# A change to a kernel

A Trainium2 kernel in Tile. Each change is traced through the code before it is run; then its result is given, and at the end why.

## The inputs

From the reference program:

~~~python
D_MODEL = 1024
BATCH = 1
SEQ = 256
DEPTH = 2
CHUNK = 64
HEAD_DIM = 64
EPS = 1e-6
ATTN_HEADS = 8
ATTN_WIDTH = ATTN_HEADS * HEAD_DIM
LEFT_CHUNKS = 8
BAND_CHUNKS = LEFT_CHUNKS + 1
BAND_LEN = BAND_CHUNKS * CHUNK
MAX_REL = 128
REL_TABLE = MAX_REL + CHUNK
SSM_WIDTH = D_MODEL // 4
SSM_GROUP = 16
SSM_GROUPS = SSM_WIDTH // SSM_GROUP
SSM_STATE = 64
DT_MIN = 1e-3
DT_MAX = 1e-1
RET_HEADS = 4
RET_WIDTH = RET_HEADS * HEAD_DIM
ROPE_BASE = 10000.0
MIX_WIDTH = ATTN_WIDTH + SSM_WIDTH + RET_WIDTH
IN_WIDTH = 3 * ATTN_WIDTH + SSM_WIDTH + 4 * RET_WIDTH
N_GROUPS = 4
EXPERTS_PER_GROUP = 8
N_EXPERTS = N_GROUPS * EXPERTS_PER_GROUP
TOP_K = 2
EXPERT_FF = 256
kernel_name = "hybrid_streaming_encoder_hmoe"
~~~

The reference program's inputs, by name, type and shape:

~~~text
x: float32 [1, 256, 1024]
c: float32 [1, 1024]
norm1_g: float32 [2, 1024]
norm2_g: float32 [2, 1024]
w_ada: float32 [2, 1024, 6144]
b_ada: float32 [2, 6144]
w_in: float32 [2, 1024, 2816]
attn_rel_bias: float32 [2, 8, 192]
ssm_a_re: float32 [2, 16, 64]
ssm_a_im: float32 [2, 16, 64]
ssm_log_dt: float32 [2, 16]
ssm_b_re: float32 [2, 16, 64, 16]
ssm_b_im: float32 [2, 16, 64, 16]
ssm_c_re: float32 [2, 16, 16, 64]
ssm_c_im: float32 [2, 16, 16, 64]
ssm_d: float32 [2, 256]
ssm_w_glu: float32 [2, 256, 256]
ssm_b_glu: float32 [2, 256]
ret_gn_g: float32 [2, 256]
w_out: float32 [2, 1024, 1024]
moe_w_group: float32 [2, 1024, 4]
moe_b_group: float32 [2, 4]
moe_w_expert: float32 [2, 1024, 32]
moe_b_expert: float32 [2, 32]
moe_w_gate: float32 [2, 32, 1024, 256]
moe_w_up: float32 [2, 32, 1024, 256]
moe_w_down: float32 [2, 32, 256, 1024]
final_g: float32 [1024]
~~~

## The kernel

This version passes the check below. Parts that the changes do not touch are left out, as marked.

~~~python
import collections
import contextlib
import numpy as np
import concourse.bacc as bacc
import concourse.bass as bass
import concourse.tile as tile
from concourse import mybir
from concourse.bass_utils import run_bass_kernel_spmd
F32 = mybir.dt.float32
F32R = mybir.dt.float32r
BF16 = mybir.dt.bfloat16
I32 = mybir.dt.int32
# ... lines 13 to 15 left out
L = 2
# ... lines 17 to 39 left out
def body(tc, I, O):
    nc = tc.nc
    V, G, A, PE, SP = nc.vector, nc.gpsimd, nc.scalar, nc.tensor, nc.sync
    with tc.tile_pool(name="cp", bufs=1) as cp, tc.tile_pool(name="ring", bufs=NW) as ring, \
            tc.tile_pool(name="pp", bufs=2, space=bass.MemoryType.PSUM) as pp:
# ... lines 45 to 60 left out
        def sb(shape, tag, dt=F32):
            name, a, b = now
            return (a if tag in FIRST[name] else b).tile(shape, dt, name=nm(tag), tag=tag, bufs=BUFS[name].get(tag, 1))
        def tagged(tag):
            return lambda shape, dt=F32: sb(shape, tag, dt)
        b4, b2, y2, b1_ = (tagged(t) for t in ("b4", "b2", "y2", "b1"))
# ... lines 67 to 70 left out
        def ps(tag):
            return pp.tile([128, 512], F32, name=nm(tag), tag=tag, bufs=2)
# ... lines 73 to 82 left out
        def load_wout(l, j):
            t = ring.tile([128, 2048], F32, name=nm("w"), tag="w")
            SP.dma_start(t.rearrange("p (k n) -> p k n", k=2),
                         I["w_out"][l, j * 256:(j + 1) * 256].rearrange("(k p) n -> p k n", p=128))
            return t
        turn = [0]
        def wslot():
            i = turn[0] % (NW + NW2 + NW3)
            turn[0] += 1
# ... lines 92 to 96 left out
        def load_gu(l, e, h):
            t = wslot()
            src = I["wgu"][l, e, h] if isinstance(e, int) else I["wgu"][l, bass.ds(e, 1), h].rearrange("o p n -> (o p) n")
            SP.dma_start(t, src)
            return t.rearrange("p (k n) -> p k n", k=4)
        def load_wd(l, e):
            t = wslot().rearrange("p (f n) -> p f n", f=2)
            src = I["moe_w_down"][l, e] if isinstance(e, int) else \
                I["moe_w_down"][l, bass.ds(e, 1)].rearrange("o r n -> (o r) n")
            SP.dma_start(t, src.rearrange("(f p) n -> p f n", p=128))
            return t.rearrange("p f (h n) -> p f h n", h=2)
        def part_gu(l, e, k):
            t = y2([128, 512])
            o = k % 4 * 512
            A.dma_start(t, I["wgu"][l, e, k // 4][:, o:o + 512])
            return t
        def part_wd(l, e, f, h):
            t = y2([128, 512])
            A.dma_start(t, I["moe_w_down"][l, e, f * 128:(f + 1) * 128, h * 512:(h + 1) * 512])
            return t
        cst = cp.tile([128, NCST], F32, name="cst")
        A.dma_start(cst, I["cst"])
        ada0 = [load_ada(0, 0, k) for k in range(8)]
        x = cp.tile([128, 2, 1024], F32, name="x")
        A.dma_start(x, I["x"].rearrange("o (t p) d -> p (o t) d", p=128))
        par, prb = {}, {}
        def load_par(l, eng):
            par[l] = sb([128, NPAR], "par")
            eng.dma_start(par[l], I["par"][l])
        def load_prb(l, eng):
            prb[l] = cp.tile([128, NPRB], F32, name=f"prb{l}", tag="prb")
            eng.dma_start(prb[l], I["prb"][l])
# ... lines 129 to 131 left out
        def Pm(l, n):
            if n in PRB:
                return prb[l][:, PRB[n][0]:PRB[n][1]]
            if n in PAR:
                return par[l][:, PAR[n][0]:PAR[n][1]]
            w = (CST[n][1] - CST[n][0]) // L
            return cst[:, CST[n][0] + l * w:CST[n][0] + (l + 1) * w]
        ident = C("ident")
        mhalf = cp.tile([128, 4], F32, name="mhalf")
        G.memset(mhalf, -0.5)
        ones_bf = cp.tile([128, 128], BF16, name="ones_bf")
        G.memset(ones_bf, 1.0)
# ... lines 144 to 146 left out
        A.activation(th, C("c"), AF.Tanh, scale=0.5)
        c1 = cp.tile([128, 8], F32, name="cc1")
        V.scalar_tensor_tensor(c1, th, 1.0, C("c"), op0=ALU.add, op1=ALU.mult)
        V.tensor_scalar(c1, c1, 0.5, None, op0=ALU.mult)
# ... lines 151 to 155 left out
        def ada(l, g, wt):
            acc = ps("ac")
# ... lines 158 to 161 left out
        def ada_slot(l, j):
            g, k = 1 + j // 8, j % 8
            if k == 0:
                ada_acc[l, g] = ps("ac")
            acc = ada_acc[l, g]
            w = ahead.pop((l, "ada", j), None) or load_ada(l, g, k)
# ... lines 168 to 170 left out
        def ada_row(acc):
            row = y2([128, 512])
            A.activation(row, acc, AF.Copy)
            return row
        def ada_finish(l, g, row):
            tp = ps("tr")
            for f in range(4):
                PE.transpose(tp[:, f * 128:(f + 1) * 128], row[:, f * 128:(f + 1) * 128], ident)
            V.tensor_tensor(modT[l][:, g * 16:(g + 1) * 16].rearrange("p (t f) -> p t f", t=4),
                            tp.rearrange("p (f t r) -> p t f r", f=4, t=4)[:, :, :, 0],
                            Pm(l, "bada")[:, g * 16:(g + 1) * 16].rearrange("p (t f) -> p t f", t=4), op=ALU.add)
        def mod(l, i):
            return modT[l][:, i * 8:(i + 1) * 8]
        def gate_row(l, i, dst, h):
            along(mod(l, i), dst, h)
        def along(v, dst, h):
            p = ps("tr")
# ... lines 188 to 190 left out
            A.activation(dst[:, h * 512:(h + 1) * 512], p, AF.Copy)
        def rsqrt(v, w, tag):
            y = sb([128, w], tag + "y")
            G.tensor_tensor(y, v, mhalf[:, :w], op=ALU.pow)
# ... lines 195 to 212 left out
        def rms(dst):
            r = rms_scale(dst[:, 0, 0:512])
            V.tensor_scalar(dst[:, 0], x[:, 0], r[:, 0:1], None, op0=ALU.mult)
            A.activation(dst[:, 1], x[:, 1], AF.Copy, scale=r[:, 1:2])
        def round_(dst, src, scale):
            MAGIC = 12582912.0
            V.tensor_scalar(dst, src, scale, MAGIC, op0=ALU.mult, op1=ALU.add)
            V.tensor_scalar(dst, dst, -MAGIC, None, op0=ALU.add)
# ... lines 221 to 253 left out
        def mod2pi(dst, src, n):
            round_(n, src, 1.0 / TWO_PI)
            V.scalar_tensor_tensor(dst, n, -C1, src, op0=ALU.mult, op1=ALU.add)
            V.scalar_tensor_tensor(dst, n, -C2, dst, op0=ALU.mult, op1=ALU.add)
            V.scalar_tensor_tensor(dst, n, -C3, dst, op0=ALU.mult, op1=ALU.add)
            V.tensor_scalar(dst, dst, PI, -PI, op0=ALU.min, op1=ALU.max)
        def sincos(sn, cs, ang, half, neg=False):
            A.activation(sn, ang, AF.Sin, scale=(-1.0 if neg else 1.0))
            A.activation(half, ang, AF.Sin, scale=0.5)
# ... lines 263 to 271 left out
        def s5_prep():
            ldt = C("ldt")
            _, dt = expm1(ldt, 16, "e1")
            live = sb([128, 16], "live")
# ... lines 276 to 278 left out
            V.tensor_tensor(zr, C("are"), dt, op=ALU.mult)
# ... lines 280 to 297 left out
            V.tensor_tensor(m2, C("are"), C("are"), op=ALU.mult)
# ... lines 299 to 302 left out
            V.tensor_tensor(t, nr, C("are"), op=ALU.mult)
# ... lines 304 to 306 left out
            V.tensor_tensor(t, ni, C("are"), op=ALU.mult)
            V.tensor_tensor(t2, nr, C("aim"), op=ALU.mult)
            V.tensor_tensor(t, t, t2, op=ALU.subtract)
# ... lines 310 to 316 left out
            for src, tc_, ts_ in ((ph, fine_c, fine_s), (ph16, crs_c, crs_s)):
                ang = b1_([128, 16, 16])
                red = b1_([128, 16, 16])
                nn = b1_([128, 16, 16])
# ... lines 321 to 323 left out
        def s5_layer_prep(l):
            bt = []
            bre = Pm(l, "bre").rearrange("p (t c) -> p t c", t=8)
            bim = Pm(l, "bim").rearrange("p (t c) -> p t c", t=8)
            cr = co_re[:, l * 8:(l + 1) * 8].unsqueeze(2).to_broadcast([128, 8, 32])
            ci = co_im[:, l * 8:(l + 1) * 8].unsqueeze(2).to_broadcast([128, 8, 32])
            for q in range(2):
                b1 = b1_([128, 8, 32])
                b2 = b1_([128, 8, 32])
                V.tensor_tensor(b1, bre, (cr, ci)[q], op=ALU.mult)
                V.tensor_tensor(b2, bim, (ci, cr)[q], op=ALU.mult)
                V.tensor_tensor(b1, b1, b2, op=(ALU.subtract, ALU.add)[q])
                z = sb([128, 2, 128], "bT")
                p = ps("tr")
                b1f = b1.rearrange("p t c -> p (t c)")
                for h in range(2):
                    PE.transpose(p[:, h * 128:(h + 1) * 128], b1f[:, h * 128:(h + 1) * 128], ident)
                A.activation(z.rearrange("p h s -> p (h s)"), p[:, 0:256], AF.Copy)
                bt.append(z)
            ncim = b1_([128, 256])
# ... lines 344 to 350 stand in the diff
                q = l * 8 + st
                E = E_[st] = b2([128, 2, 256])
                t1 = b1_([128, 16, 16])
                t2 = b1_([128, 16, 16])
                fc = fine_c[:, q, None, :].to_broadcast([128, 16, 16])
                fs = fine_s[:, q, None, :].to_broadcast([128, 16, 16])
                gc = crs_c[:, q, :].unsqueeze(2).to_broadcast([128, 16, 16])
# ... lines 358 to 360 left out
                G.tensor_tensor(t1, gc, fc, op=ALU.mult)
                G.tensor_tensor(t2, gs, fs, op=ALU.mult)
                G.tensor_tensor(Ec, t1, t2, op=ALU.subtract)
                G.tensor_tensor(t1, gc, fs, op=ALU.mult)
                G.tensor_tensor(t2, gs, fc, op=ALU.mult)
                G.tensor_tensor(Es, t1, t2, op=ALU.add)
            def inner(st0):
                bus = [ps("sc").rearrange("p (h s) -> p h s", h=2) for _ in range(2)]
                for c in range(2):
                    for i, bu in enumerate(bus):
                        o, h = 32 * ((st0 + i) % 4), st0 // 4
                        PE.matmul(bu[:, c], prep[0][c][o:o + 32, h, :], uT[o:o + 32, h, :], start=True, stop=True,
                                  tile_position=(o, 0))
                for i, bu in enumerate(bus):
                    scan(st0 + i, bu)
            def scan(st, bu):
                q = l * 8 + st
                E = E_.pop(st)
# ... lines 379 to 382 left out
                V.tensor_tensor(m1[:, 0], m1[:, 0], m2[:, 1], op=ALU.subtract)
# ... lines 384 to 392 left out
                z_[st] = z1, z2
            def outer(h):
                if h == 0:
                    end["y"] = ps("ac").rearrange("p (h s) -> p h s", h=2)
                for i in range(4):
                    for j in range(4):
                        st = 4 * h + j
                        z1, z2 = z_[st]
                        w = (Pm(l, "cre"), Pm(l, "cre"), prep[1], Pm(l, "cim"))[i][:, st * 32:st * 32 + 32]
# ... lines 402 to 406 left out
            def finish():
                v = b2([128, 2, 256])
                for h in range(2):
                    V.scalar_tensor_tensor(v[:, h], uT[:, h], Pm(l, "dskip")[:, h:h + 1], end["y"][:, h],
# ... lines 411 to 415 left out
                A.activation(t, t, AF.Tanh, scale=0.7978845608028654)
# ... lines 417 to 421 left out
            def glu():
                v, t, tf, vf = end["v"]
                zp = ps("sc").rearrange("p (h s) -> p h s", h=2)
                wg = Pm(l, "wglu").rearrange("p (k n) -> p k n", k=2)
                for f in range(2):
                    for k in range(2):
                        PE.matmul(zp[:, f], wg[:, k, f * 128:(f + 1) * 128], v[:, k], start=(k == 0), stop=(k == 1))
                for f in range(2):
                    A.activation(t[:, f], zp[:, f], AF.Tanh, bias=prep[2][:, f:f + 1])
                V.scalar_tensor_tensor(tf, tf, 1.0, vf, op0=ALU.add, op1=ALU.mult)
                A.activation(yT[0][:, 4:6, :], t, AF.Copy)
                G.tensor_tensor(yT[1][:, 4:6, :], t, yT[0][:, 4:6, :].bitcast(F32), op=ALU.subtract)
            return tables, inner, outer, finish, glu
        def attention(l, qT, kT, v, bias, yT):
            s_, p_ = {}, {}
            def scores(hp):
                scs = [ps("sc") for _ in range(2)]
                for a, b, q0, k1 in ((0, 256, 128, 256), (256, 384, 0, 128)):
                    for j, sc in enumerate(scs):
                        o = slice(64 * j, 64 * j + 64)
                        PE.matmul(sc[:, a:b], qT[o, hp, q0:q0 + 128], kT[o, hp, 0:k1], start=True, stop=True,
                                  tile_position=(64 * j, 0))
                for j, sc in enumerate(scs):
                    softmax(2 * hp + j, sc)
            def softmax(h, sc):
                s = s_[h] = y2([128, 512])
                mx = sb([128, 2], "mx")
                sm = sb([128, 2], "smx")
                V.tensor_tensor_reduce(s[:, 0:256], sc[:, 0:256], bias[h // 4][:, h % 4, :], -1.0, 3e38,
                                       op0=ALU.add, op1=ALU.min, accum_out=mx[:, 0:1])
                V.tensor_tensor_reduce(s[:, 256:384], sc[:, 256:384], bias[h // 4][:, h % 4, 128:256], -1.0, 3e38,
                                       op0=ALU.add, op1=ALU.min, accum_out=mx[:, 1:2])
                A.activation(s[:, 0:256], s[:, 0:256], AF.Exp, bias=mx[:, 0:1], scale=-1.0, accum_out=sm[:, 0:1])
                A.activation(s[:, 256:384], s[:, 256:384], AF.Exp, bias=mx[:, 1:2], scale=-1.0, accum_out=sm[:, 1:2])
                V.reciprocal(sm, sm)
                A.activation(s[:, 0:256], s[:, 0:256], AF.Copy, scale=sm[:, 0:1])
                A.activation(s[:, 256:384], s[:, 256:384], AF.Copy, scale=sm[:, 1:2])
            def turn(h):
                s = s_.pop(h)
                tp = ps("tr")
                PE.transpose(tp[:, 0:128], s[:, 256:384], ident)
                PE.transpose(tp[:, 128:256], s[:, 0:128], ident)
                PE.transpose(tp[:, 256:384], s[:, 128:256], ident)
                pT = p_[h] = y2([128, 512])
                A.activation(pT[:, 0:384], tp[:, 0:384], AF.Copy)
            def mix(hp):
                op = ps("ac")
                pT = [p_.pop(2 * hp + j) for j in range(2)]
                for t in range(2):
                    for j in range(2):
                        o, hc = 64 * j, slice((2 * hp + j) * 64, (2 * hp + j) * 64 + 64)
                        q, k = ((slice(0, 256), slice(0, 256)), (slice(128, 256), slice(256, 384)))[t]
                        PE.matmul(op[o:o + 64, q], v[:, t, hc], pT[j][:, k], start=(t == 0), stop=(t == 1),
                                  tile_position=(0, o), skip_group_check=True)
# ... lines 476 to 482 stand in the diff
            def start():
                T_["q"], T_["k"] = (y2([128, 2, 256]) for _ in range(2))
                T_["s"] = [y2([128, 512])[:, 0:384] for _ in range(4)]
            def rope(t):
                a = T_["a", t] = y2([128, 16, 32])
                b = y2([128, 8, 2, 32])
                qv = qkr[:, t].rearrange("p (h f) -> p h f", f=32)
                qv2 = qkr[:, t].rearrange("p (h j f) -> p h j f", j=2, f=32)
# ... lines 491 to 495 left out
                V.tensor_tensor(av[:, :, 0, :], av[:, :, 0, :], b[:, :, 0, :], op=ALU.subtract)
                V.tensor_tensor(av[:, :, 1, :], av[:, :, 1, :], b[:, :, 1, :], op=ALU.add)
            def turn(t):
                af = T_.pop(("a", t)).rearrange("p h f -> p (h f)")
                tp = ps("tr")
                for c in range(4):
                    PE.transpose(tp[:, c * 128:(c + 1) * 128], af[:, c * 128:(c + 1) * 128], ident)
                tk = slice(t * 128, (t + 1) * 128)
                for i, n in enumerate("qk"):
                    A.activation(T_[n][:, :, tk], tp[:, i * 256:(i + 1) * 256].rearrange("p (c s) -> p c s", c=2), AF.Copy)
            def scores(c):
                scs = [ps("sc") for _ in range(2)]
                kTr, qTr = T_["k"], T_["q"]
                for a, b, k0, q0 in ((0, 256, 0, 0), (256, 384, 128, 128)):
                    for j, sc in enumerate(scs):
                        o = slice(64 * j, 64 * j + 64)
                        PE.matmul(sc[:, a:b], kTr[o, c, k0:k0 + 128], qTr[o, c, q0:256], start=True, stop=True,
                                  tile_position=(64 * j, 0))
                for j, sc in enumerate(scs):
# ... lines 515 to 518 left out
                    A.activation(s[:, 128:256], sc[:, 128:256], AF.Copy)
            def mix(t):
                sT = T_["s"]
                yp = ps("tr")
                for h in range(4):
                    ye, vc = yp[:, h * 64:(h + 1) * 64], slice(h * 64, (h + 1) * 64)
                    PE.matmul(ye, sT[h][:, t * 128:(t + 1) * 128], vgr[:, 0, vc], start=True, stop=(t == 0))
                    if t:
                        PE.matmul(ye, sT[h][:, 256:384], vgr[:, 1, vc], start=False, stop=True)
                y = b1_([128, 4, 64])
                A.activation(y.rearrange("p h e -> p (h e)"), yp[:, 0:256], AF.Copy)
# ... lines 530 to 532 left out
                V.tensor_tensor(y, y, mu.unsqueeze(2).to_broadcast([128, 4, 64]), op=ALU.subtract)
                sq = b1_([128, 4, 64])
# ... lines 535 to 539 left out
                V.tensor_tensor(y, y, r.unsqueeze(2).to_broadcast([128, 4, 64]), op=ALU.mult)
                tg = T_["g", t] = b1_([128, 256])
                gr = vgr[:, t, 256:512]
                A.activation(tg, gr, AF.Tanh, scale=0.5)
                V.scalar_tensor_tensor(tg, tg, 1.0, gr, op0=ALU.add, op1=ALU.mult)
                V.tensor_tensor(tg, tg, y.rearrange("p h e -> p (h e)"), op=ALU.mult)
            def out(t):
                tg = T_.pop(("g", t))
# ... lines 548 to 561 stand in the diff
        def split_w(w):
            par_[0] += 1
            with tc.high_priority(offset=PRIO):
                wh = sb([128, 2, 512], "wh", F32R)
                A.activation(wh[:, 0], w, AF.Copy)
                lo_eng[par_[0] % len(lo_eng)].tensor_tensor(wh[:, 1], w, wh[:, 0].bitcast(F32), op=ALU.subtract)
            return wh
        THREE = ((0, 0), (0, 1), (1, 0))
        def product(a, get_w, ks, turned, evac, step, banks=None, last=True):
            pt = banks or [ps("mm") for _ in range(2)]
            n = len(ks)
            whs = {}
            def half(i, t):
                k = ks[i]
                first, end = banks is None and i == 0, last and i == n - 1
                if turned:
                    for f in range(2):
                        fs = slice((2 * t + f) * 128, (2 * t + f + 1) * 128)
                        for m, (x_, w_) in enumerate(THREE):
                            PE.matmul(pt[t][:, f * 256:(f + 1) * 256], whs[i][:, w_, fs], a[x_][:, k],
                                      start=first and f + m == 0, stop=end and m == 2, skip_group_check=True)
                else:
                    ts_ = slice(t * 128, (t + 1) * 128)
                    for m, (x_, w_) in enumerate(THREE):
                        PE.matmul(pt[t], a[x_][:, k, ts_], whs[i][:, w_], start=first and m == 0, stop=end and m == 2)
            def done(t):
                with tc.high_priority(offset=PRIO):
                    evac(t, pt[t])
            for i in range(n):
                whs[i] = split_w(get_w(ks[i]))
                half(i, 0)
                if not last or i < n - 3:
                    half(i, 1)
                elif i == n - 1:
                    done(0)
                    for j in range(n - 3, n):
                        half(j, 1)
# ... lines 599 to 605 stand in the diff
            def run(g):
                for f, args in todo.pop(g, ()):
                    f(*args)
            with tc.manual_schedule(engines={mybir.EngineType.PE}):
                lo_eng[:] = [V]
                early_ada = sum((l, "ada", j) in ahead for j in range(16))
                for j in range(early_ada):
                    ada_slot(l, j)
                wu = load_win(l, 0).rearrange("p (k n) -> p k n", k=8)
                load_par(l, SP)
                uT = sb([128, 2, 256], "uT")
                yT = [big(F32R).rearrange("p (c s) -> p c s", c=8) for _ in range(2)]
                prep = []
                tables, inner, outer, finish, glu = s5(l, prep, uT, yT)
                for st in range(2):
                    tables(st)
                whu = [split_w(wu[:, k:k + 2].rearrange("p k n -> p (k n)")) for k in range(0, 8, 2)]
                if l:
                    rms(xn)
                h2 = [early(F32R).rearrange("p (c s) -> p c s", c=8) for _ in range(2)]
                sh, a = mod(l, 0), sb([128, 8], "acol")
                V.scalar_tensor_tensor(a, mod(l, 1), 1.0, Pm(l, "g1n"), op0=ALU.add, op1=ALU.mult)
                for c in range(0, 8, 2):
                    p = ps("tr").rearrange("p (c s) -> p c s", c=2)
                    for j in range(2):
                        for t in range(2):
                            PE.transpose(p[:, j, t * 128:(t + 1) * 128], xn[:, t, (c + j) * 128:(c + j + 1) * 128], ident)
                    h = y2([128, 2, 256])
                    for j in range(2):
                        s_, a_ = sh[:, c + j:c + j + 1], a[:, c + j:c + j + 1]
                        if c % 4:
                            A.activation(h[:, j], p[:, j], AF.Identity, bias=s_, scale=a_)
                        else:
                            V.tensor_scalar(h[:, j], p[:, j], a_, s_, op0=ALU.mult, op1=ALU.add)
                    A.activation(h2[0][:, c:c + 2], h, AF.Copy)
                    V.tensor_tensor(h2[1][:, c:c + 2], h, h2[0][:, c:c + 2].bitcast(F32), op=ALU.subtract)
                pu = ps("mm")
                for k2 in range(4):
                    for k in (0, 1):
                        for f in range(2):
                            fs = slice(k * 256 + f * 128, k * 256 + (f + 1) * 128)
                            for m, (x_, w_) in enumerate(THREE):
                                PE.matmul(pu[:, f * 256:(f + 1) * 256], whu[k2][:, w_, fs], h2[x_][:, 2 * k2 + k],
                                          start=k2 + k + m + f == 0, stop=k2 + k + m == 6, skip_group_check=True)
                A.activation(uT.rearrange("p f s -> p (f s)"), pu, AF.Copy)
                prep.extend(pre())
                win = {}
                def get_win(b):
                    def get(k):
                        i = 1 + 2 * b + k // 4
                        if k % 4 == 0:
# ... lines 657 to 742 stand in the diff
                        tmp = y2([128, 512])
                        V.tensor_tensor(tmp, p, gr1[:, hs], op=ALU.mult)
# ... lines 745 to 757 stand in the diff
            wr = Pm(l, "wr").rearrange("p (k n) -> p k n", k=8)
            sh2 = mod(l, 3)
            a2 = a2s[l] = cp.tile([128, 8], F32, name=nm("a2"), tag="a2")
            V.scalar_tensor_tensor(a2, mod(l, 4), 1.0, Pm(l, "g2n"), op0=ALU.add, op1=ALU.mult)
            p = ps("tr")
            for k in range(8):
                PE.matmul(p[0:40, 0:1], wr[:, k, :], sh2[:, k:k + 1], start=(k == 0), stop=(k == 7))
            lc = cp.tile([40, 1], F32, name=nm("lc"), tag="lc")
            A.activation(lc, p[0:40, 0:1], AF.Copy)
            V.tensor_tensor(wr, wr, a2.unsqueeze(2).to_broadcast([128, 8, 40]), op=ALU.mult)
            rbs[l] = lc
        def route_bias(l):
            p = ps("tr")
            PE.matmul(p[:, 0:40], rbs[l].to_broadcast([40, 128]), ident[0:40, 0:40], start=True, stop=True)
            V.tensor_tensor(Pm(l, "rb"), Pm(l, "rb"), p[:, 0:40], op=ALU.add)
        def route(l, filler, scaled):
            wr = Pm(l, "wr").rearrange("p (k n) -> p k n", k=8)
            xT = {}
            pl = ps("sc")
            def turned(h, t):
                xT[h, t] = b2([128, 512])
                p = ps("tr")
# ... lines 780 to 786 left out
            ss = squares.pop()
            scr = y2([128, 512])
            row_squares(ss, 1, 0, scr)
            for h, t in ((0, 0), (0, 1), (1, 0)):
                p = turned(h, t)
                A.activation(xT[h, t], p, AF.Copy)
            logits(0, 0)
            p = turned(1, 1)
# ... lines 795 to 805 left out
            for t in range(2):
                V.scalar_tensor_tensor(lg[:, t], pl[:, t * 40:(t + 1) * 40], r[:, t:t + 1], Pm(l, "rb"),
# ... lines 808 to 828 left out
            V.scalar_tensor_tensor(flat(ev2), flat(oh1), -1e30, flat(ev), op0=ALU.mult, op1=ALU.add)
# ... lines 830 to 839 left out
            pq = ps("tr")
# ... lines 841 to 848 left out
            def weights():
# ... lines 850 to 852 left out
                V.tensor_tensor(ge, lg[:, :, 32:36], m5[:, :, 4:5].to_broadcast([128, 2, 4]), op=ALU.subtract)
                e = sb([128, 2, 5], "ee")
                V.tensor_tensor(e.rearrange("p t g -> p (t g)"), m2, m1, op=ALU.subtract)
# ... lines 856 to 871 left out
            def order():
                pc = ps("ac")
# ... lines 874 to 879 left out
                V.scalar_tensor_tensor(key, cnt[:, FIX:NE], 64.0, own, op0=ALU.mult, op1=ALU.subtract)
# ... lines 881 to 887 left out
                def sorted_(dst, src):
                    V.tensor_tensor(tmp, oh, src[:, None, :].to_broadcast(sq), op=ALU.mult)
                    V.tensor_reduce(dst, tmp, axis=AX.X, op=ALU.add)
# ... lines 891 to 908 left out
        def matrix(D_, at, pos, w):
            n = pos.shape[2]
            for t in range(2):
                V.tensor_tensor(D_[:, t, at:at + n * w].rearrange("p (e s) -> p e s", s=w),
                                C("iota")[:, None, 0:w].to_broadcast([128, n, w]),
                                pos[:, t].unsqueeze(2).to_broadcast([128, n, w]), op=ALU.is_equal)
        def experts(posm, comb, xhi, xlo, a2, sh2, gr2, l, ahead=True, D0=None, between=None, order=None):
            hg, Dm = {}, {}
            rounds = []
            if ahead:
                numi, posd, comd = order
                _, num = nc.values_load_multi_w_load_instructions(
                    numi[0:1, :], engines=(mybir.EngineType.SP,), min_val=FIX, max_val=NE - 1,
                    skip_runtime_bounds_check_because="sums of a permutation's 0/1 rows times FIX..NE-1")
                i = 0
                while i < NE:
# ... lines 925 to 927 left out
                    j = slice(i - FIX, i - FIX + n) if i >= FIX else slice(i, i + n)
# ... lines 929 to 931 left out
            else:
                for r in range(16):
                    j = slice(2 * r, 2 * r + 2)
                    rounds.append((r // 4, r % 4 * 128, CAP, posm[:, :, j], comb[:, :, j], [2 * r, 2 * r + 1]))
            last = {r[0]: i for i, r in enumerate(rounds)}
            def gather(blk):
                Dm[blk] = b4([128, 2, 512], F32R)
                for b, po, w, pos, _, _ in rounds:
                    if b == blk:
                        matrix(Dm[blk], po, pos, w)
                gathered(blk, slice(0, rounds[last[blk]][1] + 128), 1)
            def gathered(blk, ss, n):
                pc = {}
                w = ss.stop - ss.start
                for c0 in range(0, 8, n):
                    for i in range(0, 4, 2):
                        for c in range(c0, c0 + n):
                            if i == 0:
                                pc[c] = ps(("tr", "ac")[c // 2 % 2])[:, 0:w]
                            cs = slice(c * 128, (c + 1) * 128)
# ... lines 952 to 954 left out
                    for c in range(c0, c0 + n):
                        if (blk, c) not in hg:
                            hg[blk, c] = b2([128, 512])
                        h = hg[blk, c][:, ss]
                        if c % 2 or n > 1 and c in (0, 2):
                            A.activation(h, pc[c], AF.Identity, bias=sh2[:, c:c + 1], scale=a2[:, c:c + 1])
                        else:
                            V.tensor_scalar(h, pc[c], a2[:, c:c + 1], sh2[:, c:c + 1], op0=ALU.mult, op1=ALU.add)
            def slots(r):
                blk, po, w, _, cmb, es = rounds[r]
                Dc = b1_([128, 2, 128])
                for t in range(2):
                    G.tensor_tensor(Dc[:, t].rearrange("p (e s) -> p e s", s=w),
                                    Dm[blk][:, t, po:po + 128].bitcast(F32).rearrange("p (e s) -> p e s", s=w),
                                    cmb[:, t].unsqueeze(2).to_broadcast([128, len(es), w]), op=ALU.mult)
                tp = ps("tr")
                for t in range(2):
                    PE.transpose(tp[:, t * 128:(t + 1) * 128], Dc[:, t], ident)
                cw = sb([128, 1], "cw")
                V.tensor_reduce(cw, tp[:, 0:256], axis=AX.X, op=ALU.add)
                sT = b1_([128, 256], F32R)
                V.tensor_scalar(sT, tp[:, 0:256], 0.0, None, op0=ALU.is_gt)
                return cw, sT
            def gate_up(r, cw):
                blk, po, w, _, _, es = rounds[r]
                gu = ps("mm")
                if ahead:
                    ws = [[load_gu(l, e, h) for e in es] for h in range(2)]
                for k, j in [(k, j) for k in range(8) for j in range(len(es))] if ahead else \
                        [(k, j) for j in range(len(es)) for k in range(8)]:
                    o = w * j
                    PE.matmul(gu[o:o + w, :], hg[blk, k][:, po + o:po + o + w],
                              ws[k // 4][j][:, k % 4] if ahead else part_gu(l, es[j], k),
                              start=(k == 0), stop=(k == 7), tile_position=(0, o))
                si = b1_([128, 256])
                A.activation(si, gu[:, 0:256], AF.Silu)
                act = b1_([128, 256])
                V.scalar_tensor_tensor(act, gu[:, 256:512], cw, si, op0=ALU.mult, op1=ALU.mult)
                return act
            def turned(act):
                tq = ps("mm")
                for f in range(2):
                    PE.transpose(tq[:, f * 128:(f + 1) * 128], act[:, f * 128:(f + 1) * 128], ident)
                aT = b1_([128, 256])
                A.activation(aT, tq[:, 0:256], AF.Copy)
                return aT
            def down(r, aT):
                _, _, w, _, _, es = rounds[r]
                yp = [ps("sc") for _ in range(2)]
# ... lines 1004 to 1012 left out
            def outputs(yp, end=False):
                out = []
                for h in range(2):
# ... lines 1016 to 1021 left out
                    A.activation(yh, y, AF.Copy)
                    yl = y2([128, 512], F32R)
                    V.tensor_tensor(yl, y, yh.bitcast(F32), op=ALU.subtract)
                    out.append((yh, yl))
                return out
            def scatter(sT, ys):
                for h, (yh, yl) in enumerate(ys):
                    hs = slice(h * 512, (h + 1) * 512)
                    for t in range(2):
                        p = ps(("ac", "tr")[h])
# ... lines 1032 to 1038 left out
            if not ahead:
                for r in range(16):
# ... lines 1041 to 1043 left out
                    scatter(sT, outputs(down(r, turned(gate_up(r, cw)))))
                return
            sTs, ys, aT = {}, {}, {}
            def downs(r, end=False):
                ys[r] = outputs(down(r, aT.pop(r)), end)
            def scatters(n):
                for r in sorted(ys)[:len(ys) - n]:
                    scatter(sTs.pop(r), ys.pop(r))
            def run(rs):
                with tc.manual_schedule(engines={mybir.EngineType.PE}):
                    for r in rs:
                        blk, po, _, _, _, es = rounds[r]
                        if r == 0:
                            Dm[0] = D0
                            gathered(0, slice(0, 256), 4)
# ... lines 1059 to 1064 left out
                        if r == 0:
                            gathered(0, slice(256, rounds[last[0]][1] + 128), 1)
                        if len(es) == 2:
# ... lines 1068 to 1070 left out
                            aT[r] = turned(act)
                        else:
# ... lines 1073 to 1075 left out
                            aT[r] = turned(act)
# ... lines 1077 to 1084 left out
        def moe(l, more):
            gr2 = sb([128, 1024], "gr2")
            turn[0] = 0
            nxt = [(k, load_ada(l + 1, 0, k, wslot())) for k in range(8)] if more else []
            acc = ps("ac") if more else None
            rows = [(l, 5, gr2, h) for h in range(2)]
            def filler(n):
                if rows and n > 1:
                    for a in rows:
                        gate_row(*a)
# ... lines 1095 to 1103 left out
            def scaled(r):
                for t in range(2):
                    for h in range(2):
                        hs = slice(h * 512, (h + 1) * 512)
                        if t and h:
                            G.tensor_scalar(xhi[:, t, hs], x[:, t, hs], r[:, t:t + 1], None, op0=ALU.mult)
                        else:
                            A.activation(xhi[:, t, hs], x[:, t, hs], AF.Copy, scale=r[:, t:t + 1])
            with tc.manual_schedule(engines={mybir.EngineType.PE, mybir.EngineType.DVE}):
# ... lines 1113 to 1115 left out
                for h in range(2):
                    hs = slice(h * 512, (h + 1) * 512)
                    for t in range(2):
                        V.scalar_tensor_tensor(xlo[:, t, hs], x[:, t, hs], r[:, t:t + 1], xhi[:, t, hs].bitcast(F32),
                                               op0=ALU.mult, op1=ALU.subtract)
# ... lines 1121 to 1133 left out
                fetch(l + 1)
        def fetch(n):
            for j in range(5):
                ahead[n, "ada", j] = load_ada(n, 1, j)
            ahead[n, 0] = load_win(n, 0)
        with phase("prep"):
            s5_prep()
        for l in range(L):
# ... lines 1142 to 1152 stand in the diff
                load_prb(l + 1, SP)
        with phase("fin"):
            fg = b4([128, 1024])
            for h in range(2):
                along(cst[:, CST["fg"][0]:CST["fg"][1]], fg, h)
            o = big().rearrange("p (t d) -> p t d", t=2)
            r = rms_scale(o[:, 0, 0:512])
            for h in range(2):
                hs = slice(h * 512, (h + 1) * 512)
                for t in range(2):
                    V.scalar_tensor_tensor(o[:, t, hs], x[:, t, hs], r[:, t:t + 1], fg[:, hs], op0=ALU.mult, op1=ALU.mult)
                    SP.dma_start(O["out"].rearrange("o (t p) d -> p (o t) d", p=128)[:, t, hs], o[:, t, hs])
# ... lines 1165 to 1182 left out
def prepare(inp):
# ... lines 1184 to 1202 left out
    prb = np.zeros((L, 128, NPRB), f)
    for l in range(L):
        wr = np.concatenate([inp["moe_w_expert"][l], inp["moe_w_group"][l], np.zeros((D, 4), f)], axis=1)
        rb = np.concatenate([inp["moe_b_expert"][l], inp["moe_b_group"][l], np.full(4, -1e30, f)])
        v = {"bglu": col(inp["ssm_b_glu"][l], 2), "dskip": col(inp["ssm_d"][l], 2), "gng": col(inp["ret_gn_g"][l], 2),
# ... lines 1208 to 1216 left out
        for n, (a, b) in PAR.items():
            par[l][:, a:b] = v[n]
        for n, (a, b) in PRB.items():
            prb[l][:, a:b] = v[n]
    w = inp["w_in"]
    win = np.empty((L, 11, 128, 2048), f)
    def cols(l, a, b):
# ... lines 1224 to 1230 stand in the diff
    rb = inp["attn_rel_bias"]
    q = np.arange(128)[:, None]
    k = np.arange(128)[None, :]
    off = np.clip(k - 128 - q, -128, 63) + 128
    dia = np.clip(k - q, -128, 63) + 128
    bias = np.stack([rb[:, :, off], rb[:, :, dia]], axis=2)
    bias = np.ascontiguousarray(bias.transpose(0, 3, 1, 2, 4)).reshape(L, 128, 2048)
# ... lines 1238 to 1240 left out
    return {"x": inp["x"], "cst": cst, "par": par, "prb": prb, "w_ada": inp["w_ada"], "win": win, "bias": bias,
            "w_out": inp["w_out"], "wgu": wgu.reshape(L, NE, 2, 128, 2048), "moe_w_down": inp["moe_w_down"]}
def kernel(**inputs):
    arrays = prepare(inputs)
    nc = bacc.Bacc("TRN2", target_bir_lowering=False, num_devices=1, dynamic_dma_scratch_size=1024)
    I = {}
    feed = {}
    for n, a in arrays.items():
        a = np.ascontiguousarray(a)
        feed[f"in_{n}_dram"] = a
        I[n] = nc.dram_tensor(f"in_{n}_dram", a.shape, mybir.dt.from_np(a.dtype), kind="ExternalInput").ap()
    O = {"out": nc.dram_tensor("out_0_dram", (1, S, D), F32, kind="ExternalOutput").ap()}
    with tile.TileContext(nc) as tc:
        body(tc, I, O)
    r = run_bass_kernel_spmd(nc, [feed], core_ids=[0])
    return r.results[0]["out_0_dram"]
~~~

## The check

Each version is built for the chip and then run in the instruction-level simulator with its race detector on. The run must end, and the outputs must be finite and agree with the reference within bounds. A version can fail by a data race, a semaphore race, a deadlock, NaN or inf, wrong values, a read of memory that it has not written, or a refusal by the build. The simulator fills memory that was never written with NaN and refuses most reads of bytes that still belong to an earlier tile. Tile gives a tile its slot at its first write; tiles of one tag take their slots in the order in which the code first writes them, while other ready work may be reordered; a deadlock over slots is found when the kernel is built. The race detector takes semaphore waits and drains, with what follows from them, as order. Queue order serves between TensorE's matmuls and transposes, except in the row-tile case below; on another engine it does not order a compute instruction's write after an earlier compute instruction's read, whatever the distance. It also counts as data races, when nothing orders them, two engines on one PSUM bank and 32-partition quadrant, reads included; two matmuls from different row tiles of one tiling mode into one bank and quadrant; and two Pool instructions in which different Q7 cores both read or both write the same 16 partitions, the cores being counted from each operand's start partition. A wait on an engine's compute instruction covers its earlier compute instructions. Most reads of SBUF or PSUM bytes last written under another tensor's name are refused, padding included.

## Change 1, to the kernel above

~~~diff
--- before.py
+++ after.py
@@ -344,7 +344,9 @@
             V.tensor_scalar(ncim, Pm(l, "cim"), -1.0, None, op0=ALU.mult)
             hb = sb([128, 2], "hb")
             V.tensor_scalar(hb, Pm(l, "bglu"), 0.5, None, op0=ALU.mult)
-            return bt, ncim, hb
+            hg = sb([128, 2], "hgn")
+            V.tensor_scalar(hg, Pm(l, "gng"), 0.5, None, op0=ALU.mult)
+            return bt, ncim, hb, hg
         def s5(l, prep, uT, yT):
             E_, z_, end = {}, {}, {}
             def tables(st):
@@ -476,7 +478,7 @@
                 A.activation(yT[0][:, hp, :], op[:, 0:256], AF.Copy)
                 V.tensor_tensor(yT[1][:, hp, :], op[:, 0:256], yT[0][:, hp, :].bitcast(F32), op=ALU.subtract)
             return scores, turn, mix
-        def retention(l, qkr, vgr, yT):
+        def retention(l, prep, qkr, vgr, yT):
             cos = C("cos").rearrange("p (t f) -> p t f", t=2)
             sin = C("sin").rearrange("p (t f) -> p t f", t=2)
             T_ = {}
@@ -548,14 +550,12 @@
                 tp = ps("tr")
                 for c in range(2):
                     PE.transpose(tp[:, c * 128:(c + 1) * 128], tg[:, c * 128:(c + 1) * 128], ident)
-                gng = Pm(l, "gng")
-                yr = b1_([128, 2, 128])
+                tk = slice(t * 128, (t + 1) * 128)
                 for c in range(2):
-                    V.tensor_scalar(yr[:, c], tp[:, c * 128:(c + 1) * 128],
-                                    gng[:, c:c + 1], 0.5, op0=ALU.mult, op1=ALU.mult)
-                tk = slice(t * 128, (t + 1) * 128)
-                A.activation(yT[0][:, 6:8, tk], yr, AF.Copy)
-                V.tensor_tensor(yT[1][:, 6:8, tk], yr, yT[0][:, 6:8, tk].bitcast(F32), op=ALU.subtract)
+                    yc, gn = tp[:, c * 128:(c + 1) * 128], prep[3][:, c:c + 1]
+                    A.activation(yT[0][:, 6 + c, tk], yc, AF.Copy, scale=gn)
+                    V.scalar_tensor_tensor(yT[1][:, 6 + c, tk], yc, gn, yT[0][:, 6 + c, tk].bitcast(F32),
+                                           op0=ALU.mult, op1=ALU.subtract)
             return start, rope, turn, scores, mix, out
         par_ = [0]
         lo_eng = [V, G]
@@ -599,7 +599,7 @@
                     done(1)
                 step(i)
             return pt
-        def mixing(l, pre, xn, r4):
+        def mixing(l, pre, xn):
             todo = collections.defaultdict(list)
             def at(g, f, *args):
                 todo[g].append((f, args))
@@ -657,86 +657,81 @@
                             win[i] = load_win(l, i).rearrange("p (k n) -> p k n", k=4)
                         return win[i][:, k % 4, :]
                     return get
-                for st in range(0, 8, 2):
+                for st, g, before in ((0, 1, None), (2, 8, 1), (4, 16, 8), (6, 28, 20)):
                     for i in range(2 if st else 0):
-                        at(4 * st - 4 + i, tables, st + i)
-                    at(2 + 4 * st, inner, st)
-                for h in range(2):
-                    at(18 + 15 * h, outer, h)
-                at(35, finish)
-                at(39, glu)
+                        at(before, tables, st + i)
+                    at(g, inner, st)
+                at(22, outer, 0)
+                at(37, outer, 1)
+                at(37, finish)
                 for j in range(early_ada, 16):
                     g = 2 + int((j - early_ada) * 36 / (16 - early_ada))
                     at(g, ada_slot, l, j)
                     if j % 8 == 7:
                         at(g + 1, lambda i: ada_finish(l, i, ada_acc[l, i]), 1 + j // 8)
-                qkr, vgr = r4
-                start, rope, rturn, rscores, rmix, rout = retention(l, qkr, vgr, yT)
-                at(7, start)
-                at(8, rope, 0)
-                at(8, rope, 1)
-                at(11, rturn, 0)
-                at(12, rturn, 1)
-                for c in range(2):
-                    at(14 + c, rscores, c)
-                at(17, rmix, 0)
-                at(18, rmix, 1)
-                at(28, rout, 0)
-                at(29, rout, 1)
                 qT = b4([128, 4, 256])
                 kT = b4([128, 4, 256])
                 v = b4([128, 2, 512])
-                att = {}
-                def attend():
-                    bias = [sb([128, 1024], "r4").rearrange("p (h k) -> p h k", h=4) for _ in range(2)]
-                    for i, b in enumerate(bias):
-                        SP.dma_start(b, I["bias"][l, :, i * 1024:(i + 1) * 1024].rearrange("p (h k) -> p h k", h=4))
-                        G.memset(b.rearrange("p h (j k) -> p h j k", j=2)[0:64, :, 1, 64:128], -1e30)
-                    att["s"], att["t"], att["m"] = attention(l, qT, kT, v, bias, yT)
-                at(31, attend)
+                bias = [sb([128, 1024], "r4").rearrange("p (h k) -> p h k", h=4) for _ in range(2)]
+                for i, b in enumerate(bias):
+                    SP.dma_start(b, I["bias"][l, :, i * 1024:(i + 1) * 1024].rearrange("p (h k) -> p h k", h=4))
+                    G.memset(b.rearrange("p h (j k) -> p h j k", j=2)[0:64, :, 1, 64:128], -1e30)
+                scores, turn, mix = attention(l, qT, kT, v, bias, yT)
+                for hp, (g0, g1, g2) in enumerate(((18, 20, 25), (20, 23, 26), (23, 26, 29), (26, 29, 32))):
+                    at(g0, scores, hp)
+                    for j in range(2):
+                        at(g1 + j, turn, 2 * hp + j)
+                    at(g2, mix, hp)
+                ret = {}
+                def retain():
+                    ret["in"] = [sb([128, 2, 512], "r4") for _ in range(2)]
+                    ret["steps"] = retention(l, prep, *ret["in"], yT)
+                    ret["steps"][0]()
+                at(30, retain)
+                def later(g, i, *args):
+                    at(g, lambda: ret["steps"][i](*args))
+                for t in range(2):
+                    later(32, 1, t)
+                    later(34 + t, 2, t)
                 for c in range(2):
-                    at(34 + 2 * c, lambda c: att["s"](c), c)
-                for h in range(2):
-                    at(38 + h, lambda h: att["t"](h), h)
-                def to_token(dst):
-                    return lambda t, p: A.activation(dst[:, t], p, AF.Copy)
+                    later(37 + c, 3, c)
+                def to_v(t, p):
+                    A.activation(v[:, t], p, AF.Copy)
+                def to_vgr(t, p):
+                    A.activation(ret["in"][1][:, t], p, AF.Copy)
                 def to_qkr(t, p):
                     d = C("decay")[:, t * 8:(t + 1) * 8].unsqueeze(2).to_broadcast([128, 8, 64])
-                    V.tensor_tensor(qkr[:, t].rearrange("p (h f) -> p h f", h=8),
+                    V.tensor_tensor(ret["in"][0][:, t].rearrange("p (h f) -> p h f", h=8),
                                     p.rearrange("p (h f) -> p h f", h=8), d, op=ALU.mult)
                 def to_q(t, p):
                     A.activation(qT[:, 2 * t:2 * t + 2, :], p.rearrange("p (f s) -> p f s", f=2), AF.Copy, scale=0.125)
                 def to_k(t, p):
                     A.activation(kT[:, 2 * t:2 * t + 2, :], p.rearrange("p (f s) -> p f s", f=2), AF.Copy)
-                for b, (turned, evac) in enumerate(((False, to_qkr), (False, to_token(vgr)), (True, to_q), (True, to_k),
-                                                    (False, to_token(v)))):
+                for b, (turned, evac) in enumerate(((True, to_q), (True, to_k), (False, to_v), (False, to_qkr),
+                                                    (False, to_vgr))):
                     product(h2, get_win(b), range(8), turned, evac, lambda i: run(8 * b + i))
                 for g in sorted(todo):
                     run(g)
                 lo_eng[:] = [V]
-                wo = [load_wout(l, j).rearrange("p (k n) -> p k n", k=2) for j in (2, 3, 0, 1)]
-                wo = wo[2:] + wo[:2]
+                wo = [load_wout(l, j).rearrange("p (k n) -> p k n", k=2) for j in range(4)]
                 gr1 = b4([128, 1024])
                 bank = []
+                _, _, _, _, rmix, rout = ret["steps"]
                 def out_w(h):
                     return lambda k: wo[k // 2][:, k % 2, h * 512:(h + 1) * 512]
                 def out_chunk(k):
                     bank[:] = product(yT, out_w(0), [k], False, None, lambda i: None, banks=list(bank) or None, last=False)
-                fill = [(out_chunk, (k,)) for k in (6, 7, 4, 5)]
-                fill += [(gate_row, (l, 2, gr1, h)) for h in range(2)]
-                def next_fill():
-                    if fill:
-                        f, args = fill.pop(0)
-                        f(*args)
-                for hp in range(4):
-                    if hp < 2:
-                        att["s"](hp + 2)
-                    for h in (2 * hp + 2, 2 * hp + 3):
-                        if h < 8:
-                            att["t"](h)
-                        if hp:
-                            next_fill()
-                    att["m"](hp)
+                rmix(0)
+                rmix(1)
+                out_chunk(0)
+                gate_row(l, 2, gr1, 0)
+                out_chunk(1)
+                gate_row(l, 2, gr1, 1)
+                glu()
+                out_chunk(2)
+                rout(0)
+                out_chunk(3)
+                rout(1)
                 def to_x(h):
                     hs = slice(h * 512, (h + 1) * 512)
                     def evac(t, p):
@@ -745,13 +740,13 @@
                         V.tensor_tensor(x[:, t, hs], x[:, t, hs], tmp, op=ALU.add)
                     return evac
                 route_prep(l)
-                product(yT, out_w(0), range(4), False, to_x(0), lambda i: None, banks=bank)
+                product(yT, out_w(0), range(4, 8), False, to_x(0), lambda i: None, banks=bank)
                 ss = cp.tile([128, 2, 2], F32, name=nm("ss"), tag="ss")
                 squares.append(ss)
                 scr = y2([128, 512])
                 for t in range(2):
                     row_squares(ss, 0, t, scr)
-                product(yT, out_w(1), (4, 5, 6, 7, 0, 1, 2, 3), False, to_x(1), lambda i: route_bias(l) if i == 1 else None)
+                product(yT, out_w(1), range(8), False, to_x(1), lambda i: route_bias(l) if i == 1 else None)
         a2s, rbs = {}, {}
         squares = []
         def route_prep(l):
@@ -1142,11 +1137,10 @@
             more = l + 1 < L
             with phase("mix"):
                 xn = early().rearrange("p (t d) -> p t d", t=2)
-                r4 = [sb([128, 2, 512], "r4") for _ in range(2)]
                 if l == 0:
                     rms(xn)
                     ada(l, 0, ada0)
-                mixing(l, lambda: s5_layer_prep(l), xn, r4)
+                mixing(l, lambda: s5_layer_prep(l), xn)
             with phase("moe"):
                 moe(l, more)
             if more:
@@ -1224,7 +1218,7 @@
         return w[l][:, a:b].reshape(8, 128, b - a).transpose(1, 0, 2)
     for l in range(L):
         win[l, 0] = cols(l, 1536, 1792).reshape(128, 2048)
-        for j, a in enumerate((1792, 2304, 0, 512, 1024)):
+        for j, a in enumerate((0, 512, 1024, 1792, 2304)):
             c = cols(l, a, a + 512)
             for i in range(2):
                 win[l, 1 + 2 * j + i] = c[:, 4 * i:4 * i + 4].reshape(128, 2048)
~~~

### Trace

1. Hunks in order.
- `s5_layer_prep`: new [128,2] tile `hgn`; the returned tuple has four entries.
- `retention` takes `prep`. `out` now reads PSUM `tp` (tag "tr") directly with scale `prep[3]` and writes `yT` chunks 6 and 7.
- `mixing` loses `r4`. The step table is rewritten: `outer` at 22 and 37, `finish` at 37, attention at 18 to 32 inside the products, retention at 30 to 38.
- "r4" holds `bias` first, then `ret["in"]`. The products run q, k, v, qkr, vgr.
- Tail: `rmix`, `glu`, `rout`, `out_chunk(0..3)`; the last products run over `range(4, 8)` and `range(8)`.
- `win` column order becomes 0, 512, 1024, 1792, 2304.

2. `hgn`. `V.tensor_scalar(hg, Pm(l, "gng"), 0.5, ...)` writes both columns. `prep.extend(pre())` gives `prep[3]` before the step table is run; `prep[1]` and `prep[2]` keep their meaning. The arithmetic is still tp·gng·0.5.

3. Legality in `out`. The ACTIVATE reads PSUM with a [128,1] scale from SBUF. The `V.scalar_tensor_tensor` has one PSUM tensor input, `yc`, and one SBUF tensor input; the Trainium skill allows VectorE at most one tensor input from PSUM. V reads `yT[0]` after A wrote it, which is a tracked dependency. Legal.

4. Do weights match products? `get(k)` takes `i = 1 + 2 * b + k // 4`, so b=0 reads columns 0.. (q), b=1 512.. (k), b=2 1024.. (v), b=3 1792.. (qkr), b=4 2304.. (vgr). The evacuations are listed in the same order. They match.

5. Are the tiles written before the steps that read them? In `product`, `done(0)` and `done(1)` at i=7 come before `step(7)`. So q is ready by run(7), k by run(15), v by run(23), qkr by run(31), vgr by run(39). `scores(0)` runs at 18, `mix(0)` at 25, rope at 32, and `rmix` after the loop. `retain` runs in run(30), which is step(6) of b=3, before `to_qkr` at i=7 uses `ret["in"]`. Every name exists in time.

6. "r4" reuse. `bias` is last read in `softmax` of hp=3, issued at 26. `ret["in"][0]` is first written after run(30). All bias readers stand earlier in the code, so two slots would serve. No cycle shows here.

7. Attention order. hp=0: scores 18, turns 20 and 21, mix 25. hp=1: 20; 23, 24; 26. hp=2: 23; 26, 27; 29. hp=3: 26; 29, 30; 32. `s_` and `p_` are always filled before they are popped. For "y2", at 24 the live set is pT0 to pT3, s4 and s5, six tiles; retention later also holds q, k and four s, six tiles. The count in `BUFS` is not printed, so nothing is concluded from it.

8. S5 order. `inner(0)` at 1, then `tables(2)` and `tables(3)` also at 1, inserted after it; `inner(2)` at 8; tables 4 and 5 at 8; `inner(4)` at 16; tables 6 and 7 at 20; `inner(6)` at 28. `outer(0)` at 22 needs z 0 to 3, present since 8. `outer(1)` at 37 needs z 4 to 7, present since 28. `finish` is inserted after `outer(1)`. The data order holds.

9. PSUM tag "ac". `ps` gives `bufs=2` per tag, and tags mm, sc, tr, ac take the eight banks. Who holds "ac" inside the products?
 - `ada_slot`: `if k == 0: ada_acc[l, g] = ps("ac")`, then `acc = ada_acc[l, g]` for k=1..7. Lines 168 to 170 are left out, but eight weight slices feed that one acc, and `ada_row(acc)` reads the sum into a row for `ada_finish`.
 - `outer(0)`: `end["y"] = ps("ac")`, filled by h=0 and h=1 and read by `finish` as `end["y"][:, h]`.
 - New in this span: `mix`, `op = ps("ac")`, at 25, 26, 29 and 32.

10. Lifetimes by number, from `g = 2 + int((j - early_ada) * 36 / (16 - early_ada))`. With early_ada=0: j=8 falls at 2+18=20 and j=15 at 2+33=35. With early_ada=5 (the five slices of `fetch`): j=8 at 2+9=11 and j=15 at 2+32=34. Either way the second ada accumulator is live across 25. `end["y"]` is live from 22 to 37. At 25 both "ac" slots are therefore taken.

11. Can `mix(0)` at 25 obtain a slot? Its first write is `PE.matmul(op[o:o + 64, q], ...)`. It needs a release of the ada acc, which comes after the PE matmuls for j up to 15 at 34 or 35, or of `end["y"]`, which comes after `outer(1)`'s PE matmuls and `finish` at 37. All this stands inside `tc.manual_schedule(engines={mybir.EngineType.PE})`, so PE keeps the written order and those matmuls lie behind `mix(0)` on the same queue. Letting the other engines reorder releases neither bank. `mix(0)` waits for PE work that waits behind it.

12. Was this cycle present before? There `outer` ran at 18 and 33, `finish` at 35, and the ada slots ended by 34 or 35, two "ac" tiles at once; retention's `mix` uses `ps("tr")`, and `att["m"]` came after the last `run(g)`. The third concurrent "ac" user is introduced by `at(g2, mix, hp)`.

13. Remaining places. In the tail, `out_chunk(0..3)` reads `yT` chunks 0 to 3, written by the mixes; `wo[k // 2]` with j in order is right. `glu` writes chunks 4 and 5, and `rout` writes 6 and 7, before the product over 4 to 7. `bank` opens with start at k=0 and closes at k=7. Consistent.

14. Weighing. Data order, names, weight order and operand rules all close. The "ac" slots do not: three tiles need two slots at run(25), with PE order fixed, for either plausible early_ada and already in layer 0. The unseen lines 168 to 170 and 402 to 406 would have to avoid accumulating into their tiles to break the chain, which the surrounding code speaks against. The forecast is a slot deadlock found when the kernel is built.

Verdict before the run: it deadlocks (chance of passing: 5 in 100).

### Result

The version deadlocked.

~~~text
DeadlockException: Deadlock detected!
Tile ac_230_1184 (needed by I-1185, InstMatmult from kernel.py::476) is waiting for a slot of tag 'ac' of pool 'pp' (bufs=2); all of that tag's slots are held by ac_193_1021, ac_209_1078.
Tile wh_273_1344 (needed by I-1345, InstActivation from kernel.py::566) is waiting for a slot of tag 'wh' of pool 'mix_47' (bufs=5); all of that tag's slots are held by wh_231_1191, wh_244_1245, wh_248_1262, wh_257_1299, wh_262_1324.
Tile w_292_1456 (needed by I-1457, InstDMACopy from kernel.py::76) is waiting for a slot of tag 'w' of pool 'ring' (bufs=7); all of that tag's slots are held by w_232_1200, w_247_1260, w_258_1305, w_274_1361, w_277_1369, w_285_1410, w_289_1441.
Tile prb1_5747 (needed by I-5748, InstDMACopy from kernel.py::128) is waiting for a slot of tag 'prb' of pool 'cp' (bufs=1); all of that tag's slots are held by prb0_84.
If the tiles on a line above must be live at the same time, raise bufs= for their tag or give some of them another tag.
  line 1247, in kernel: with tile.TileContext(nc) as tc:
~~~

## Trying a fix

Step 11 found it: `ac_230_1184` is `op` of `mix(0)` at 25; `ac_193_1021` and `ac_209_1078` are, by issue order, the second ada accumulator and `end["y"]`. The other message lines follow. Giving `op` tag "tr", whose tiles are evacuated promptly, removes the third user without moving steps.

~~~diff
--- before.py
+++ after.py
@@ -468,5 +468,5 @@
                 A.activation(pT[:, 0:384], tp[:, 0:384], AF.Copy)
             def mix(hp):
-                op = ps("ac")
+                op = ps("tr")
                 pT = [p_.pop(2 * hp + j) for j in range(2)]
                 for t in range(2):
~~~

The ada sum and `end["y"]` keep the two "ac" slots, and `mix` shares "tr" with `turn`. Before `mix(0)` the "tr" tiles of turns 2 and 3 are copied to `pT`; turn 2's copy needs no later PE work beyond freeing s2, so a slot comes free. The risk is a second slot cycle, hidden behind this one, in the retention steps or the tail, where "y2" and "b1" counts are unprinted. A pass is likelier than not. Chance of passing: 77 in 100.

The patched version passed the check.

The run confirms that moving `op` to "tr" cures the fault: the version builds and its outputs pass, though the patched version was not run on a chip. Attention keeps its place inside the products. What is given up is the separation of `mix` from `turn`: both now take their tiles from the two "tr" slots. The slot counts that the forecast left open suffice. Naming the two holders rested partly on the left-out lines 168 to 170 and 402 to 406.

## Why change 1 failed

The deciding rule is a count of slots per tag, and it comes from `bufs=2` in `ps` and from the message. A tile that waits for a slot is safe only if the work that frees one can run first; here the waiting tile is first written on PE, so under `tc.manual_schedule(engines={mybir.EngineType.PE})` that work must not need a PE instruction that stands later.

Before the change, `att["m"](hp)` came after the last `run(g)`, when both banks could be released.

On a chip. The build stops while the instructions are being ordered, so no program exists and nothing reaches a chip.

The trace in hindsight. Steps 9 to 11 decided it. Recounted: 2+int(3·36/11)=11 and 2+int(10·36/11)=34 with five early slices; 2+18=20 and 2+int(15·36/16)=35 with none; all agree. Step 9 leans on left-out lines for how the ada matmuls fill `acc`; step 7 leaves the "y2" count open, and the patched version shows that it suffices.

To carry over. When a change moves steps between interleaved schedules on an engine of fixed order, list for each tag the tiles live at each step number, long-lived accumulators included. Where the count exceeds `bufs`, ask whether a slot can be freed without work that stands later on that engine.
